# Transformer layer: two gated feed-forward blocks around three gated attention branches

A Trainium2 kernel in Tile, and a series of changes to it. Each change is traced through the code, then its result is given.

`plan()` packs all weights on the host into [128, 2048] chunks, which the SP queue loads into three `raw` slots and ScalarE and VectorE split into a float32r high part and low part (`whi`, `wlo`, four slots each; `lhi`, `llo` for two lead chunks). Every product is built on TensorE from high×high, high×low and low×high matmuls that accumulate in [128, 512] fp32 tiles of the eight-slot pool `mm`, one PSUM bank each. `ffn` runs over 11 chunks of 256 hidden columns, writes the gated result to `hh` and `hl`, and `per_token` applies the down projection and layer normalisation; the attention branches, gates and output projection lie between the two calls. The first 512 hidden columns of the second `ffn` are computed early, from the lead chunks, into `lead_ps` with the tokens on the partitions, and are transposed back in `hook_lead`. The tile framework orders conflicting reads and writes of one tile as they are coded, SP is scheduled manually, and `queue_behind` adds ordering hints for some splits.

## The inputs

The reference program's inputs, by name, type and shape:

~~~text
x: float32 [1, 256, 1024]
mem: float32 [1, 256, 1024]
ffn1_w_gate: float32 [1, 1024, 2816]
ffn1_w_up: float32 [1, 1024, 2816]
ffn1_w_down: float32 [1, 2816, 1024]
ln1_g: float32 [1, 1024]
ln1_b: float32 [1, 1024]
w_in: float32 [1, 1024, 5120]
b_in: float32 [1, 5120]
attn_sinks: float32 [1, 6]
w_mem_kv: float32 [1, 1024, 512]
b_mem_kv: float32 [1, 512]
w_proj_swa: float32 [1, 384, 1024]
w_proj_moba: float32 [1, 384, 1024]
w_proj_mem: float32 [1, 256, 1024]
w_out: float32 [1, 1024, 1024]
ln2_g: float32 [1, 1024]
ln2_b: float32 [1, 1024]
ffn2_w_gate: float32 [1, 1024, 2816]
ffn2_w_up: float32 [1, 1024, 2816]
ffn2_w_down: float32 [1, 2816, 1024]
ln3_g: float32 [1, 1024]
ln3_b: float32 [1, 1024]
~~~

## The kernel

This version passes the check below.

~~~python
from contextlib import ExitStack
import numpy as np
import concourse.bass as bass
import concourse.tile as tile
from concourse import mybir
from concourse.masks import make_identity
from concourse._compat import with_exitstack
F32 = mybir.dt.float32
F32R = mybir.dt.float32r
BF16 = mybir.dt.bfloat16
AF = mybir.ActivationFunctionType
ALU = mybir.AluOpType
AX = mybir.AxisListType
P = 128
S = 256
D = 1024
KD = D // P
DFF = 2816
NF = DFF // P
NC = NF // 2
HD = 64
ALPHA = 2.0 ** 0.25
EPS = 1e-5
FAR = 1e30
SCALE = HD ** -0.5
SLOPES = [2.0 ** (-8.0 * (i + 1) / 6) for i in range(6)]
QA, KA, VA, QB, VB, QM, GT = 0, 384, 512, 640, 1408, 1792, 2048
def plan():
    def tiles(w, c):
        return w.reshape(-1, P, c).transpose(1, 0, 2).reshape(P, -1)
    def cols(name, c0):
        return lambda d: tiles(d[name][0][:, c0 : c0 + 256], 256)
    def rows(name, r0):
        return lambda d: tiles(d[name][0][r0 : r0 + 256], D)
    def segments(r0, n, segs):
        return lambda d: tiles(np.concatenate([d["w_in"][0][r0 : r0 + n, c : c + k] for c, k in segs], axis=1),
                               sum(k for _, k in segs))
    def proj(c):
        cs = slice(c * 256, (c + 1) * 256)
        return lambda d: np.concatenate(
            [d["w_proj_swa"][0][:, cs].reshape(2, 3, 64, 256).transpose(0, 2, 1, 3).reshape(P, 768),
             tiles(d["w_proj_moba"][0][:, cs], 256), tiles(d["w_proj_mem"][0][:, cs], 256)], axis=1)
    def half(name, i):
        return lambda d: tiles(d[name][0][i * 512 : (i + 1) * 512, :512], 512)
    chunks = []
    def ffn(n):
        for c in range(NC):
            for k, w in (("g", "gate"), ("u", "up")):
                lead = n == 2 and c < 2
                chunks.append(((k, n, c), f"lead{k}" if lead and c == 0 else None,
                               half(f"ffn{n}_w_{w}", c) if lead else cols(f"ffn{n}_w_{w}", c * 256)))
        for c in range(NC):
            chunks.append((("d", n, c), None, rows(f"ffn{n}_w_down", c * 256)))
    ffn(1)
    chunks.append(("mk", None, cols("w_mem_kv", 0)))
    chunks.append(("mv", None, cols("w_mem_kv", 256)))
    chunks.append(("qa0", None, segments(0, D, [(QA, 64), (QA + 192, 64), (QA + 64, 64), (QA + 256, 64)])))
    chunks.append(("qa1", None, segments(0, D, [(QA + 128, 64), (QA + 320, 64), (KA, P)])))
    for j in range(2):
        chunks.append((f"v{j}", None, segments(j * 512, 512, [(VA, P), (VB, 384)])))
    for c in range(3):
        chunks.append((("qkb", c), None, cols("w_in", QB + c * 256)))
    chunks.append(("qm", None, cols("w_in", QM)))
    for c in range(4):
        for b in range(3):
            chunks.append((("gt", c, b), None, cols("w_in", GT + b * D + c * 256)))
        if c:
            chunks.append((("proj", c - 1), None, proj(c - 1)))
    chunks.append((("proj", 3), None, proj(3)))
    for c in range(4):
        chunks.append((("out", c), None, rows("w_out", c * 256)))
    ffn(2)
    return chunks
def vectors(d):
    b = d["b_in"][0]
    qa = b[QA : QA + 384].reshape(2, 3, 64).transpose(1, 0, 2).reshape(3, P)
    parts = [qa, b[KA : KA + P], b[QB : QB + 768], b[QM:], d["b_mem_kv"][0, :256]]
    by_partition = np.concatenate([v.reshape(-1, P) for v in parts]).T
    by_column = np.concatenate([d["attn_sinks"][0], b[VA : VA + P], b[VB : VB + 384], d["b_mem_kv"][0, 256:]])
    return by_partition, by_column[None]
class Parts(tuple):
    def __new__(cls, both):
        self = super().__new__(cls, (both[:, :, 0, :], both[:, :, 1, :]))
        self.both = both
        return self
@with_exitstack
def hybrid_layer(ctx: ExitStack, tc: tile.TileContext, a: dict, out: bass.AP):
    nc = tc.nc
    ctx.enter_context(tc.manual_schedule(engines={mybir.EngineType.SP}))
    PSUM = bass.MemoryType.PSUM
    const = ctx.enter_context(tc.tile_pool(name="const", bufs=1))
    raws = ctx.enter_context(tc.tile_pool(name="raws", bufs=3))
    parts = ctx.enter_context(tc.tile_pool(name="parts", bufs=4))
    acts = ctx.enter_context(tc.tile_pool(name="acts", bufs=1))
    work = ctx.enter_context(tc.tile_pool(name="work", bufs=6))
    tiny = ctx.enter_context(tc.tile_pool(name="tiny", bufs=2))
    mm = acc = ctx.enter_context(tc.tile_pool(name="mm", bufs=8, space=PSUM))
    def split(src, hi, lo):
        nc.scalar.copy(hi, src)
        return nc.vector.tensor_sub(lo, src, hi.bitcast(F32))
    def queue_behind(ins, others):
        for o in others:
            tc.add_manual_dep(o.ins, ins.ins.name, mybir.DependencyInfo(mybir.DependencyClass.NoSync,
                                                                        mybir.DependencyReason.DATA))
    chunks = plan()
    index = {key: i for i, (key, _, _) in enumerate(chunks)}
    raw_of, part_of, lows = {}, {}, {}
    done = {"raw": 0, "part": 0}
    def load_to(n):
        while done["raw"] <= min(n, len(chunks) - 1):
            i = done["raw"]
            raw_of[i] = raws.tile([P, 2048], F32, name="raw")
            n_ = 512 if i < 4 else 2048
            for o in range(0, 2048, n_):
                nc.sync.dma_start(out=raw_of[i][:, o : o + n_], in_=a["w"][i][:, o : o + n_])
            done["raw"] += 1
    def part_to(n):
        while done["part"] <= min(n, len(chunks) - 1):
            i = done["part"]
            load_to(i)
            raw, how = raw_of.pop(i), chunks[i][1]
            if how:
                t = "1" if how == "leadg" else "2"
                hi = acts.tile([P, 2048], F32R, name="lhi", tag="A" + t)
                lo = acts.tile([P, 2048], F32R, name="llo", tag="B" + t)
            else:
                hi = parts.tile([P, 2048], F32R, name="whi")
                lo = parts.tile([P, 2048], F32R, name="wlo")
            n_ = 512 if i < 6 or index["mk"] - 4 <= i <= index["u", 2, 3] else 2048
            lows[i] = [split(raw[:, o : o + n_], hi[:, o : o + n_], lo[:, o : o + n_]) for o in range(0, 2048, n_)]
            part_of[i] = (hi, lo)
            done["part"] += 1
    def weights(key, ahead=2):
        i = index[key]
        load_to(i + 6)
        part_to(i + ahead)
        return part_of.pop(i)
    def prepare(key):
        part_to(index[key])
    def product(ps, terms, first=True, last=True):
        n = len(terms)
        for i, ((lh, ll), (rh, rl)) in enumerate(terms):
            nc.tensor.matmul(ps, lh, rh, start=first and i == 0, stop=False)
            nc.tensor.matmul(ps, lh, rl, start=False, stop=False)
            nc.tensor.matmul(ps, ll, rh, start=False, stop=last and i == n - 1)
    def two(t, *s):
        return tuple(x[s] for x in t)
    ALL = slice(None)
    def tok(t):
        return slice(t * P, (t + 1) * P)
    def feature_tile(ps, w, col, x, n=KD):
        product(ps, [(two(w, ALL, slice(k * 256 + col, k * 256 + col + P)), two(x, ALL, k, ALL)) for k in range(n)])
    def feature_tile_2(ps, w, col, x, ks=range(KD), parts_=(0, 1)):
        for part in parts_:
            for k in ks:
                wk = w[part][:, k * 256 + col : k * 256 + col + P]
                if part == 0:
                    nc.tensor.matmul(ps, wk, x.both[:, k], start=k == 0, stop=False)
                else:
                    nc.tensor.matmul(ps[:, S:], wk, x[0][:, k], start=False, stop=k == KD - 1)
    def added(dst, ps):
        b = work.tile([P, 512], F32, name="b", tag="w")[:, :S]
        nc.scalar.copy(b, ps[:, S:])
        nc.vector.tensor_add(dst, ps[:, :S], b)
    def token_tile(ps, w, x, t):
        product(ps, [(two(x, ALL, k, tok(t)), two(w, ALL, slice(k * 256, (k + 1) * 256))) for k in range(KD)])
    raw_of.update({i: raws.tile([P, 2048], F32, name="raw") for i in range(2)})
    xT = const.tile([P, 2048], F32, name="xT", tag="X0")
    QUARTERS = [slice(i * 512, (i + 1) * 512) for i in range(4)]
    FIRST = (range(0, 1), range(1, 2), range(2, 4), range(4, 6), range(6, 8))
    for q in QUARTERS:
        nc.sync.dma_start(out=xT[:, q], in_=a["xT"][:, q])
        for i in range(2):
            nc.sync.dma_start(out=raw_of[i][:, q], in_=a["w"][i][:, q])
    done["raw"] = 2
    idle = const.tile([P, 128], BF16, name="idle")
    nc.vector.memset(idle, 0.0)
    ident = const.tile([P, P], F32, name="ident")
    make_identity(nc, ident)
    half = const.tile([P, 1], F32, name="half")
    nc.vector.memset(half, -0.5)
    def tokens_of(name):
        both = acts.tile([P, KD, 2, S], F32R, name=name, tag="xT")
        return Parts(both)
    def pair_of(name, tags):
        return tuple(acts.tile([P, KD, S], F32R, name=f"{name}{i}", tag=t) for i, t in enumerate(tags))
    def transposed(src, t, dst, pool=mm):
        for b in range(2):
            ps = pool.tile([P, 512], F32, name="ps")
            for j in range(4):
                k = 4 * b + j
                nc.tensor.transpose(ps[:, j * P : (j + 1) * P], src[:, k * P : (k + 1) * P], ident)
            last = split(ps.rearrange("p (j c) -> p j c", c=P), *two(dst, ALL, slice(4 * b, 4 * b + 4), tok(t)))
        return last
    def keep_warm(n):
        ps = mm.tile([P, 512], F32, name="ps")
        for _ in range(n):
            nc.tensor.matmul(ps[:, :P], idle, idle, start=True, stop=True)
    x0T = tokens_of("x0T")
    with tc.manual_schedule(engines={mybir.EngineType.Activation, mybir.EngineType.DVE, mybir.EngineType.PE}):
        keep_warm(44)
        first = [tuple(parts.tile([P, 2048], F32R, name=nm) for nm in ("whi", "wlo")) for _ in range(2)]
        for ks in FIRST:
            q = slice(ks.start * S, ks.stop * S)
            split(xT[:, q].rearrange("p (k s) -> p k s", s=S), *two(x0T, ALL, slice(ks.start, ks.stop), ALL))
            for i in range(2):
                split(raw_of[i][:, q], *two(first[i], ALL, q))
    for i in range(2):
        del raw_of[i]
        part_of[i] = first[i]
    done["part"] = 2
    def broadcast(t, row):
        nc.sync.dma_start(out=t, in_=row.to_broadcast([P, row.shape[-1]]))
    NB = 38
    bcol = const.tile([P, NB], F32, name="bcol")
    brow = const.tile([P, 774], F32, name="brow")
    sink, bvab, bvm = brow[:, 0:6], brow[:, 6:518], brow[:, 518:774]
    dist = {nm: const.tile([P, 384], F32, name=f"dist_{nm}") for nm in ("a", "b")}
    def biases():
        nc.sync.dma_start(out=bcol, in_=a["by_partition"])
        nc.vector.tensor_scalar(bcol[:, 12:36], bcol[:, 12:36], 0.5, None, op0=ALU.mult)
        broadcast(brow, a["by_column"])
    def distances():
        for nm, d in dist.items():
            for c0, n, base in ((0, 128, 0), (128, 256, 128)):
                e = d[:, c0 : c0 + n]
                nc.gpsimd.iota(e, pattern=[[-1, n]], base=base, channel_multiplier=1,
                               allow_small_or_imprecise_dtypes=True)
                nc.gpsimd.affine_select(e, e, pattern=[[-1, n]], compare_op=ALU.is_ge, fill=FAR, base=base,
                                        channel_multiplier=1)
                if nm == "a" and base:
                    nc.gpsimd.affine_select(e, e, pattern=[[1, n]], compare_op=ALU.is_ge, fill=FAR, base=127 - base,
                                            channel_multiplier=-1)
    def halves(name, tags):
        t = [acts.tile([P, n, S], F32R, name=f"{name}{i}", tag=tags[i]) for i, n in enumerate((12, 10))]
        return lambda k, n=1: t[0][:, k : k + n, :] if k < 12 else t[1][:, k - 12 : k - 12 + n, :]
    HALVES = ((0, 512), (512, D))
    def per_token(keys, lhs, keep, after, ahead=2, between=None, ends=HALVES):
        spans = (HALVES, ends)
        py = [[acc.tile([P, 512], F32, name="ps")[:, : c1 - c0] for c0, c1 in spans[t]] for t in range(2)]
        last_k = 2 * len(keys) - 1
        def part(c, w, t, fs=None):
            for j in range(2):
                k = 2 * c + j
                for f, (c0, c1) in enumerate(spans[t]):
                    if fs is None or f in fs:
                        product(py[t][f], [(lhs(k, t), two(w, ALL, slice(j * D + c0, j * D + c1)))],
                                first=k == 0, last=k == last_k)
        held = []
        for c, key in enumerate(keys):
            w = weights(key, ahead if c >= len(keys) - keep else 2)
            if c < len(keys) - keep:
                for t in range(2):
                    part(c, w, t)
            else:
                held.append((c, w))
        for t in range(2):
            for c, w in held[:-2]:
                part(c, w, t)
            for f in range(len(spans[t])):
                if t == 1 and f == 1 and between:
                    between()
                for c, w in held[-2:]:
                    part(c, w, t, (f,))
            after(t, [(*c, ps) for c, ps in zip(spans[t], py[t])])
    def gated(g, u):
        s = work.tile([P, 512], F32, name="s", tag="w")
        nc.scalar.activation(s, g, AF.Silu)
        h = work.tile([P, 512], F32, name="h", tag="w")
        nc.vector.scalar_tensor_tensor(h, u, 0.5, s, op0=ALU.mult, op1=ALU.mult)
        return h
    def ffn(n, x, after, start=0, hooks={}, h=None, ends=HALVES):
        hh, hl = h or (halves("hh", ("A1", "A2")), halves("hl", ("B1", "B2")))
        for c in range(start, NC):
            if c in hooks:
                hooks[c](hh, hl)
            gu = []
            ps = {}
            for ks in FIRST if n == 1 and c == 0 else [range(KD)]:
                for key in ("g", "u"):
                    if ks.start == 0:
                        ps[key] = weights((key, n, c)), [mm.tile([P, 512], F32, name="ps") for _ in range(2)]
                    if len(ks) < KD:
                        for part in range(2):
                            for j in range(2):
                                feature_tile_2(ps[key][1][j], ps[key][0], j * P, x, ks, (part,))
                    else:
                        for j in range(2):
                            feature_tile_2(ps[key][1][j], ps[key][0], j * P, x)
                    if ks.stop == KD:
                        v = work.tile([P, 512], F32, name=key, tag="w")
                        for j in range(2):
                            added(v[:, j * S : (j + 1) * S], ps[key][1][j])
                        gu.append(v)
                if ks == FIRST[1]:
                    keep_warm(20)
            split(gated(*gu).rearrange("p (j s) -> p j s", s=S), hh(2 * c, 2), hl(2 * c, 2))
        per_token([("d", n, c) for c in range(NC)],
                  lambda k, t: (hh(k)[:, 0, tok(t)], hl(k)[:, 0, tok(t)]), 3, after, ahead=1, ends=ends)
    ln = acts.tile([P, 2 * D], F32, name="ln")
    ln_g, ln_b = ln[:, 0:D], ln[:, D : 2 * D]
    def gains(n):
        broadcast(ln, a["ln"][n - 1 : n, :])
    def normalize(t, pss, resid, put, k=1.0):
        unit = min(c1 - c0 for c0, c1, _ in pss)
        st = tiny.tile([P, 4, 6], F32, name="st")[:, : D // unit, :]
        rs = []
        for c0, c1, ps in pss:
            r = work.tile([P, 512], F32, name="r", tag="w")[:, : c1 - c0]
            nc.vector.scalar_tensor_tensor(r, resid[:, t, c0:c1], k * ALPHA, ps, op0=ALU.mult, op1=ALU.add)
            for c in range(c0, c1, unit):
                nc.vector.bn_stats(st[:, c // unit, :], r[:, c - c0 : c - c0 + unit])
            rs.append((slice(c0, c1), r))
        mv = tiny.tile([P, 2], F32, name="mv")
        nc.vector.bn_aggr(mv, st)
        ve = tiny.tile([P, 1], F32, name="ve")
        nc.vector.tensor_scalar(ve, mv[:, 1:2], k * k * EPS, None, op0=ALU.add)
        rstd = tiny.tile([P, 1], F32, name="rstd")
        nc.gpsimd.tensor_tensor(rstd, ve, half, op=ALU.pow)
        for i in range(len(rs) + 1):
            if i < len(rs):
                s, r = rs[i]
                nc.vector.scalar_tensor_tensor(r, r, mv[:, 0:1], ln_g[:, s], op0=ALU.subtract, op1=ALU.mult)
            if i > 0:
                s, r = rs[i - 1]
                d, then = put(t, s, r)
                last = nc.vector.scalar_tensor_tensor(d, r, rstd, ln_b[:, s], op0=ALU.mult, op1=ALU.add)
                if then:
                    then()
        return last
    def norm_into(resid, dst, k=1.0):
        return lambda t, pss: normalize(t, pss, resid, lambda t, s, r: (dst[:, t, s], None), k)
    memT = pair_of("memT", ("C", "E"))
    x_sb = const.tile([P, 2, D], F32, name="x_sb", tag="X0")
    def hook_1(hh, hl):
        nc.sync.dma_start(out=x_sb, in_=a["x"][0].rearrange("(t p) c -> p t c", p=P))
        biases()
        distances()
    def hook_2(hh, hl):
        gains(1)
        raw = raws.tile([P, 2048], F32, name="raw")
        nc.sync.dma_start(out=raw, in_=a["memT"])
        split(raw, *(t.rearrange("p k s -> p (k s)") for t in memT))
    x1 = const.tile([P, 2, D], F32, name="x1_sb", tag="X1")
    x1T = tokens_of("x1T")
    ffn(1, x0T, norm_into(x_sb, x1), hooks={4: hook_1, 7: hook_2})
    km = tuple(const.tile([P, 2, S], F32R, name=f"km{i}") for i in range(2))
    vm = tuple(const.tile([P, 2, 256], F32R, name=f"vm{i}") for i in range(2))
    def biased(ps, bc, hi, lo):
        nc.scalar.activation(hi, ps, AF.Identity, bias=bcol[:, bc : bc + 1])
        nc.vector.scalar_tensor_tensor(lo, ps, bcol[:, bc : bc + 1], hi.bitcast(F32), op0=ALU.add, op1=ALU.subtract)
    def values(ps, bias, dst):
        n = ps.shape[-1]
        v = work.tile([P, 512], F32, name="v", tag="w")[:, :n]
        nc.vector.tensor_add(v, ps, bias)
        split(v, *dst)
    w = weights("mk", 1)
    for j in range(2):
        ps = mm.tile([P, 512], F32, name="ps")
        feature_tile(ps[:, :S], w, j * P, memT)
        biased(ps[:, :S], 36 + j, *two(km, ALL, j, ALL))
    transposed(x1[:, 0, :], 0, x1T)
    w = weights("mv", 1)
    for t in range(2):
        ps = mm.tile([P, 512], F32, name="ps")
        token_tile(ps[:, :256], w, memT, t)
        values(ps[:, :256], bvm, two(vm, ALL, t, ALL))
        if t == 0:
            transposed(x1[:, 1, :], 1, x1T)
    tb = acts.tile([P, 12, S], F32R, name="qk_b", tag="B1")
    ta = acts.tile([P, 12, S], F32R, name="qk_a", tag="B2")
    qkb = (tb[:, 0:6, :], tb[:, 6:12, :])
    qa, ka, qm = (ta[:, 0:3, :], ta[:, 3:6, :]), (ta[:, 6:7, :], ta[:, 7:8, :]), (ta[:, 8:10, :], ta[:, 10:12, :])
    vab = acts.tile([P, 2, 2, 512], F32R, name="vab", tag="A2")
    vs = {"a": tuple(vab[:, i, :, 0:128] for i in range(2)), "b": tuple(vab[:, i, :, 128:512] for i in range(2)), "m": vm}
    o_of = {"a": qa, "b": tuple(x[:, 0:3, :] for x in qkb), "m": qm}
    def tiles(key, dests):
        w = weights(key)
        for j, (bc, dst, i) in enumerate(dests):
            ps = mm.tile([P, 512], F32, name="ps")
            feature_tile(ps[:, :S], w, j * P, x1T)
            biased(ps[:, :S], bc, *two(dst, ALL, i, ALL))
    pv = []
    def v_tiles(j):
        if not pv:
            pv.extend(mm.tile([P, 512], F32, name="ps") for _ in range(2))
        w = weights(f"v{j}")
        for t in range(2):
            product(pv[t], [(two(x1T, ALL, 4 * j + kk, tok(t)), two(w, ALL, slice(kk * 512, (kk + 1) * 512)))
                            for kk in range(4)], first=j == 0, last=j == 1)
            if j == 1:
                values(pv[t], bvab, two((vab[:, 0], vab[:, 1]), ALL, t, ALL))
    HEADS = {"a": [(qa, i, s, ka, 0, i + 3 * s) for i in range(3) for s in range(2)],
             "b": [(qkb, i, s, qkb, 3 + i, 2 * i + s) for i in range(3) for s in range(2)],
             "m": [(qm, i, s, km, i, 2 * i + s) for i in range(2) for s in range(2)]}
    SPANS = {"a": ((0, 0, 128), (1, 128, 384)), "b": ((0, 0, 128), (1, 128, 384)), "m": ((0, 0, 256), (1, 256, 512))}
    probs, turned = {}, {}
    def scores(nm):
        n, w = len(HEADS[nm]), SPANS[nm][-1][-1]
        sc = acts.tile([P, n, w], F32, name=f"sc_{nm}", tag="E" if nm == "m" else "C")
        m = tiny.tile([P, 6, 2], F32, name="m")
        raw = []
        for e in range(0, n, 2):
            pair = HEADS[nm][e : e + 2]
            pss = [acc.tile([P, 512], F32, name="ps") for _ in pair]
            for t, c0, c1 in SPANS[nm]:
                for i, (a_, b_) in enumerate(((0, 0), (0, 1), (1, 0))):
                    for ps, (q, qi, s, k, ki, _) in zip(pss, pair):
                        r = slice(s * 64, (s + 1) * 64)
                        nc.tensor.matmul(ps[:, c0:c1], q[a_][r, qi, tok(t)], k[b_][r, ki, 0 : c1 - c0],
                                         start=i == 0, stop=i == 2)
            for ps, (*_, h) in zip(pss, pair):
                if nm == "m":
                    nc.vector.tensor_reduce(m[:, len(raw), :], ps.rearrange("p (t c) -> p t c", t=2), axis=AX.X, op=ALU.max)
                    raw.append(ps)
                else:
                    nc.vector.scalar_tensor_tensor(sc[:, len(raw), :], dist[nm], -SLOPES[h] / SCALE, ps[:, :w],
                                                   op0=ALU.mult, op1=ALU.add)
                    raw.append(sc[:, len(raw), :])
        if nm != "m":
            for t, c0, c1 in SPANS[nm]:
                nc.vector.tensor_reduce(m[:, :n, t], sc[:, :, c0:c1], axis=AX.X, op=ALU.max)
        ssum = tiny.tile([P, 6, 2], F32, name="ssum")
        negm = tiny.tile([P, 6, 2], F32, name="negm")
        nc.vector.tensor_scalar(negm[:, :n, :], m[:, :n, :], -SCALE, None, op0=ALU.mult)
        pairs = lambda v, t: v[:, :, t].rearrange("p (i s) -> p i s", s=2)
        sk = sink.rearrange("p (s i) -> p i s", s=2)
        if nm == "a":
            for t in range(2):
                nc.vector.scalar_tensor_tensor(pairs(negm, t), sk, -1.0, pairs(negm, t), op0=ALU.mult, op1=ALU.min)
        for e in range(n):
            for t, c0, c1 in SPANS[nm]:
                nc.scalar.activation(sc[:, e, c0:c1], raw[e][:, c0:c1], AF.Exp, bias=negm[:, e, t : t + 1],
                                     scale=SCALE, accum_out=ssum[:, e, t : t + 1])
        if nm == "a":
            es = tiny.tile([P, 6, 2], F32, name="es")
            for t in range(2):
                nc.vector.tensor_add(pairs(es, t), pairs(negm, t), sk)
            nc.scalar.activation(es, es, AF.Exp)
            nc.vector.tensor_add(ssum, ssum, es)
        rs = tiny.tile([P, 6, 2], F32, name="rs")
        nc.vector.reciprocal(rs[:, :n, :], ssum[:, :n, :])
        for e in range(n):
            for t, c0, c1 in SPANS[nm]:
                nc.vector.tensor_scalar(sc[:, e, c0:c1], sc[:, e, c0:c1], rs[:, e, t : t + 1], None, op0=ALU.mult)
        probs[nm] = sc
    def turn(nm, i):
        sc = probs[nm]
        got = []
        for cs in ((0, 256), (128, 384)) if nm == "m" else ((0, 128), (256,)):
            n = len(cs) * P
            pt = acc.tile([P, 512], F32, name="ps")
            for s in range(2):
                for j, c in enumerate(cs):
                    nc.tensor.transpose(pt[:, s * n + j * P : s * n + (j + 1) * P], sc[:, 2 * i + s, c : c + P], ident)
            p = tuple(work.tile([P, 512], F32R, name="p", tag="w")[:, : 2 * n] for _ in range(2))
            last = split(pt[:, : 2 * n], *p)
            got.append(p)
        turned[nm, i] = got
        return last
    def weigh(nm, i):
        vi = slice(0, P) if nm == "a" else slice(i * P, (i + 1) * P)
        po = acc.tile([P, 512], F32, name="ps")
        for kt, p in enumerate(turned.pop((nm, i))):
            o = po
            if p[0].shape[-1] == 256:
                o = po.rearrange("p (s t c) -> p s t c", s=2, t=2)[:, :, 1, :]
                p = tuple(x.rearrange("p (s c) -> p s c", s=2) for x in p)
            product(o, [(two(vs[nm], ALL, kt, vi), p)], first=kt == 0, last=kt == 1)
        for s in range(2):
            q = slice(s * 64, (s + 1) * 64)
            split(po[q, s * S : (s + 1) * S], *two(o_of[nm], q, i, ALL))
    gates = acts.tile([P, 2, 6, S], F32, name="gates", tag="A1")
    gate_w = {}
    def gate_chunk(c, b, js=(0, 1)):
        if js[0] == 0:
            gate_w[c, b] = weights(("gt", c, b))
        for j in js:
            ps = mm.tile([P, 512], F32, name="ps")
            k = 12 + 8 * b + 2 * c + j
            g = gates[:, c % 2, 2 * b + j, :]
            if c < 2:
                feature_tile(ps[:, :S], gate_w[c, b], j * P, x1T)
                nc.scalar.activation(g, ps[:, :S], AF.Tanh, bias=bcol[:, k : k + 1], scale=0.5)
            else:
                feature_tile_2(ps, gate_w[c, b], j * P, x1T)
                added(g, ps)
                nc.scalar.activation(g, g, AF.Tanh, bias=bcol[:, k : k + 1], scale=0.5)
    tiles("qa0", [(0, qa, 0), (1, qa, 1)])
    tiles("qa1", [(2, qa, 2), (3, ka, 0)])
    v_tiles(0)
    scores("a")
    v_tiles(1)
    tiles(("qkb", 0), [(4, qkb, 0), (5, qkb, 1)])
    gains(2)
    tiles(("qkb", 1), [(6, qkb, 2), (7, qkb, 3)])
    turn("a", 0)
    tiles(("qkb", 2), [(8, qkb, 4), (9, qkb, 5)])
    weigh("a", 0)
    turn("a", 1)
    tiles("qm", [(10, qm, 0), (11, qm, 1)])
    weigh("a", 1)
    turn("a", 2)
    gate_chunk(0, 0)
    weigh("a", 2)
    scores("b")
    gate_chunk(0, 1)
    scores("m")
    gate_chunk(0, 2)
    turn("b", 0)
    gate_chunk(1, 0)
    weigh("b", 0)
    turn_b1 = turn("b", 1)
    gate_chunk(1, 1, (0,))
    weigh("b", 1)
    turn("b", 2)
    gate_chunk(1, 1, (1,))
    weigh("b", 2)
    turn("m", 0)
    gate_chunk(1, 2, (0,))
    weigh("m", 0)
    turn("m", 1)
    gate_chunk(1, 2, (1,))
    weigh("m", 1)
    queue_behind(turn_b1, lows[index["gt", 2, 0]])
    mixed = []
    def mix(c):
        w = weights(("proj", c))
        if not mixed:
            mixed.extend(pair_of("mT", ("C", "E")))
        for j in range(2):
            ys = []
            for b, (nm, k0, n) in enumerate((("a", 0, 3), ("b", 3, 3), ("m", 6, 2))):
                ps = mm.tile([P, 512], F32, name="ps")[:, :S]
                feature_tile(ps, two(w, ALL, slice(k0 * 256, None)), j * P, o_of[nm], n=n)
                y = work.tile([P, 512], F32, name="y", tag="w")[:, :S]
                nc.vector.scalar_tensor_tensor(y, gates[:, c % 2, 2 * b + j, :], 1.0, ps, op0=ALU.add, op1=ALU.mult)
                ys.append(y)
            nc.gpsimd.tensor_add(ys[0], ys[0], ys[1])
            nc.gpsimd.tensor_add(ys[0], ys[0], ys[2])
            split(ys[0], *two(mixed, ALL, 2 * c + j, ALL))
    for c in range(4):
        if c in (1, 2):
            for b in range(3):
                gate_chunk(c + 1, b)
        mix(c)
    x2 = const.tile([P, 2, D], F32, name="x2_sb", tag="X0")
    x2T = tokens_of("x2T")
    normed = []
    def norm2(t, pss):
        normed.append(norm_into(x1, x2, 2.0)(t, pss))
    per_token([("out", c) for c in range(4)], lambda k, t: two(mixed, ALL, k, tok(t)), 3, norm2, ahead=2,
              between=lambda: transposed(x2[:, 0, :], 0, x2T, mm))
    gains(3)
    lead = [(c, key) for c in range(2) for key in ("g", "u")]
    lead_w, lead_ps = {}, {}
    for t in range(2):
        for key in ("g", "u"):
            lead_ps[key, t] = mm.tile([P, 512], F32, name="ps")
        for c, key in lead:
            if t == 0:
                lead_w[key, c] = weights((key, 2, c), 1)
            if (t, c, key) == (0, 1, "u"):
                x2T_last = transposed(x2[:, 1, :], 1, x2T, acc)
            product(lead_ps[key, t], [(two(x2T, ALL, 4 * c + k, tok(t)), two(lead_w[key, c], ALL, slice(k * 512, (k + 1) * 512)))
                                      for k in range(4)], first=c == 0, last=c == 1)
    for t, key in enumerate(("g", "u")):
        queue_behind(normed[t], lows[index[key, 2, 1]])
    lead_h = [gated(lead_ps["g", t], lead_ps["u", t]) for t in range(2)]
    h2 = (halves("hh", ("A1", "A2")), halves("hl", ("B1", "B2")))
    def hook_lead(hh, hl):
        for t in range(2):
            ps = acc.tile([P, 512], F32, name="ps")
            for j in range(4):
                nc.tensor.transpose(ps[:, j * P : (j + 1) * P], lead_h[t][:, j * P : (j + 1) * P], ident)
            split(ps.rearrange("p (j c) -> p j c", c=P), hh(0, 4)[:, :, tok(t)], hl(0, 4)[:, :, tok(t)])
    def finish(t, pss):
        def put(t, s, r):
            return r, lambda: nc.sync.dma_start(out=out[0, tok(t), s], in_=r)
        normalize(t, pss, x2, put)
    ffn(2, x2T, finish, start=2, hooks={3: hook_lead}, h=h2, ends=((0, 512), (512, 768), (768, D)))
    for key in ("g", "u"):
        queue_behind(x2T_last, lows[index[key, 2, 2]])
def kernel(**inputs):
    import concourse.bacc as _bacc
    from concourse.bass_utils import run_bass_kernel_spmd as _run
    d = {name: np.asarray(v) for name, v in inputs.items()}
    by_partition, by_column = vectors(d)
    laid_out = {
        "x": d["x"],
        "xT": d["x"][0].T.reshape(KD, P, S).transpose(1, 0, 2).reshape(P, KD * S),
        "memT": d["mem"][0].T.reshape(KD, P, S).transpose(1, 0, 2).reshape(P, KD * S),
        "w": np.stack([layout(d) for _, _, layout in plan()]),
        "by_partition": by_partition,
        "by_column": by_column,
        "ln": np.stack([np.concatenate([d[f"ln{n}_g"][0], d[f"ln{n}_b"][0]]) for n in (1, 2, 3)]),
    }
    nc = _bacc.Bacc("TRN2", target_bir_lowering=False, num_devices=1, dynamic_dma_scratch_size=1024)
    arrays, args = {}, {}
    for name, v in laid_out.items():
        v = np.ascontiguousarray(v)
        arrays[f"in_{name}_dram"] = v
        args[name] = nc.dram_tensor(f"in_{name}_dram", v.shape, mybir.dt.from_np(v.dtype), kind="ExternalInput").ap()
    out = nc.dram_tensor("out_0_dram", (1, S, D), F32, kind="ExternalOutput").ap()
    with tile.TileContext(nc) as tc:
        hybrid_layer(tc, args, out)
    r = _run(nc, [arrays], core_ids=[0])
    return r.results[0]["out_0_dram"]
~~~

## The check

Each version is built for the chip and then run in the instruction-level simulator with its race detector on. The run must end, and the outputs must be finite and agree with the reference within bounds. A version can fail by a data race (a PSUM bank conflict among them), a semaphore race, a deadlock, NaN or inf, wrong values, a read of memory that it has not written, or a refusal by the build. The simulator fills memory that was never written with NaN and refuses most reads of bytes that still belong to an earlier tile. Tile gives a tile its slot at its first write; tiles of one tag take their slots in the order in which the code first writes them, while other ready work may be reordered; a deadlock over slots is found when the kernel is built.

## Change 1, to the kernel above

~~~diff
--- before.py
+++ after.py
@@ -275,25 +275,16 @@
             if c in hooks:
                 hooks[c](hh, hl)
             gu = []
-            ps = {}
-            for ks in FIRST if n == 1 and c == 0 else [range(KD)]:
-                for key in ("g", "u"):
-                    if ks.start == 0:
-                        ps[key] = weights((key, n, c)), [mm.tile([P, 512], F32, name="ps") for _ in range(2)]
-                    if len(ks) < KD:
-                        for part in range(2):
-                            for j in range(2):
-                                feature_tile_2(ps[key][1][j], ps[key][0], j * P, x, ks, (part,))
-                    else:
-                        for j in range(2):
-                            feature_tile_2(ps[key][1][j], ps[key][0], j * P, x)
-                    if ks.stop == KD:
-                        v = work.tile([P, 512], F32, name=key, tag="w")
-                        for j in range(2):
-                            added(v[:, j * S : (j + 1) * S], ps[key][1][j])
-                        gu.append(v)
-                if ks == FIRST[1]:
-                    keep_warm(20)
+            for key in ("g", "u"):
+                w = weights((key, n, c))
+                ps = [mm.tile([P, 512], F32, name="ps") for _ in range(2)]
+                for ks in [range(i, i + 2) for i in range(0, KD, 2)] if n == 1 and c == 0 else [range(KD)]:
+                    for j in range(2):
+                        feature_tile_2(ps[j], w, j * P, x, ks)
+                v = work.tile([P, 512], F32, name=key, tag="w")
+                for j in range(2):
+                    added(v[:, j * S : (j + 1) * S], ps[j])
+                gu.append(v)
             split(gated(*gu).rearrange("p (j s) -> p j s", s=S), hh(2 * c, 2), hl(2 * c, 2))
         per_token([("d", n, c) for c in range(NC)],
                   lambda k, t: (hh(k)[:, 0, tok(t)], hl(k)[:, 0, tok(t)]), 3, after, ahead=1, ends=ends)
~~~

The change computes each ffn chunk's gate product to its end before its up product, walks the first chunk of the first ffn in pairs of k, and drops the `keep_warm(20)` call. Two things are to be checked: whether the `start` and `stop` flags of `feature_tile_2` keep one accumulation per `ps[j]` across the `ks` ranges, and whether the new first-write order of `whi`, `wlo`, `ps` and `work` tiles always finds a slot.

In the first chunk each `ps[j]` sees `ks` = 0–1, 2–3, 4–5, 6–7. Part 0 writes all 512 columns with `start=k == 0`; part 1 writes `ps[:, S:]` with `start=False`. So of the 16 matmuls on `ps[j]` only the first has a true `start`, and the only true `stop` is on the last, part 1 at k = 7. A tile is 512 fp32, 2 KiB, one bank, so the start of `ps[1]` clears no bit of `ps[0]`. Each bank holds one unbroken sum.

`first` fills two of the four `whi` and `wlo` slots, and the two `weights` calls of chunk 0 fill the rest. The fifth write comes with `weights(("g", 1, 1))` and needs chunk 0's slot, which the g matmuls traced before it release. Of eight `ps` slots `keep_warm(44)` takes one and each ffn chunk four; `added` frees them. In `work` the first writes run b, g, b, b, u, b, s, h, at most three of them live in code order in six slots, and each wait is for a reader already traced. The dropped `keep_warm(20)` tile had no reader.

Verdict: it passes the check.

Result: the version passed the check.

## Change 2, on top of change 1

~~~diff
--- before.py
+++ after.py
@@ -40,15 +40,11 @@
         return lambda d: np.concatenate(
             [d["w_proj_swa"][0][:, cs].reshape(2, 3, 64, 256).transpose(0, 2, 1, 3).reshape(P, 768),
              tiles(d["w_proj_moba"][0][:, cs], 256), tiles(d["w_proj_mem"][0][:, cs], 256)], axis=1)
-    def half(name, i):
-        return lambda d: tiles(d[name][0][i * 512 : (i + 1) * 512, :512], 512)
     chunks = []
     def ffn(n):
         for c in range(NC):
             for k, w in (("g", "gate"), ("u", "up")):
-                lead = n == 2 and c < 2
-                chunks.append(((k, n, c), f"lead{k}" if lead and c == 0 else None,
-                               half(f"ffn{n}_w_{w}", c) if lead else cols(f"ffn{n}_w_{w}", c * 256)))
+                chunks.append(((k, n, c), f"lead{k}" if (n, c) == (2, 0) else None, cols(f"ffn{n}_w_{w}", c * 256)))
         for c in range(NC):
             chunks.append((("d", n, c), None, rows(f"ffn{n}_w_down", c * 256)))
     ffn(1)
@@ -150,14 +146,11 @@
         return slice(t * P, (t + 1) * P)
     def feature_tile(ps, w, col, x, n=KD):
         product(ps, [(two(w, ALL, slice(k * 256 + col, k * 256 + col + P)), two(x, ALL, k, ALL)) for k in range(n)])
-    def feature_tile_2(ps, w, col, x, ks=range(KD), parts_=(0, 1)):
-        for part in parts_:
-            for k in ks:
-                wk = w[part][:, k * 256 + col : k * 256 + col + P]
-                if part == 0:
-                    nc.tensor.matmul(ps, wk, x.both[:, k], start=k == 0, stop=False)
-                else:
-                    nc.tensor.matmul(ps[:, S:], wk, x[0][:, k], start=False, stop=k == KD - 1)
+    def feature_tile_2(ps, w, col, x, ks=range(KD)):
+        for k in ks:
+            wh, wl = two(w, ALL, slice(k * 256 + col, k * 256 + col + P))
+            nc.tensor.matmul(ps, wh, x.both[:, k], start=k == 0, stop=False)
+            nc.tensor.matmul(ps[:, S:], wl, x[0][:, k], start=False, stop=k == KD - 1)
     def added(dst, ps):
         b = work.tile([P, 512], F32, name="b", tag="w")[:, :S]
         nc.scalar.copy(b, ps[:, S:])
@@ -467,16 +460,10 @@
         if js[0] == 0:
             gate_w[c, b] = weights(("gt", c, b))
         for j in js:
-            ps = mm.tile([P, 512], F32, name="ps")
+            ps = mm.tile([P, 512], F32, name="ps")[:, :S]
+            feature_tile(ps, gate_w[c, b], j * P, x1T)
             k = 12 + 8 * b + 2 * c + j
-            g = gates[:, c % 2, 2 * b + j, :]
-            if c < 2:
-                feature_tile(ps[:, :S], gate_w[c, b], j * P, x1T)
-                nc.scalar.activation(g, ps[:, :S], AF.Tanh, bias=bcol[:, k : k + 1], scale=0.5)
-            else:
-                feature_tile_2(ps, gate_w[c, b], j * P, x1T)
-                added(g, ps)
-                nc.scalar.activation(g, g, AF.Tanh, bias=bcol[:, k : k + 1], scale=0.5)
+            nc.scalar.activation(gates[:, c % 2, 2 * b + j, :], ps, AF.Tanh, bias=bcol[:, k : k + 1], scale=0.5)
     tiles("qa0", [(0, qa, 0), (1, qa, 1)])
     tiles("qa1", [(2, qa, 2), (3, ka, 0)])
     v_tiles(0)
@@ -553,8 +540,7 @@
                 lead_w[key, c] = weights((key, 2, c), 1)
             if (t, c, key) == (0, 1, "u"):
                 x2T_last = transposed(x2[:, 1, :], 1, x2T, acc)
-            product(lead_ps[key, t], [(two(x2T, ALL, 4 * c + k, tok(t)), two(lead_w[key, c], ALL, slice(k * 512, (k + 1) * 512)))
-                                      for k in range(4)], first=c == 0, last=c == 1)
+            token_tile(lead_ps[key, t][:, c * 256 : (c + 1) * 256], lead_w[key, c], x2T, t)
     for t, key in enumerate(("g", "u")):
         queue_behind(normed[t], lows[index[key, 2, 1]])
     lead_h = [gated(lead_ps["g", t], lead_ps["u", t]) for t in range(2)]
~~~

The change stores the lead chunks as 256 columns over all rows, reads them with `token_tile`, interleaves both parts per k in `feature_tile_2`, and computes every gate with `feature_tile`. Two things are to be checked: whether `plan()` lays out each lead chunk in the order `token_tile` reads, and whether no `start=True` in `token_tile` or `feature_tile_2` clears bits that a later accumulating matmul in that bank needs.

`cols` passes 256 columns to `tiles(w, 256)`, which puts weight rows k·128 to k·128+127 at chunk columns k·256 to k·256+255, for k = 0..7. `token_tile` takes `slice(k * 256, (k + 1) * 256)` with `two(x, ALL, k, tok(t))`, feature block k of `x2T`. All eight blocks of `tok(0)` come from `between`, those of `tok(1)` from the call at `(0, 1, "u")`, before t = 1. The blocks agree, and chunk c yields hidden columns c·256 to c·256+255, in the place `gated` reads them.

Each `lead_ps` is one bank, and its c = 0 group of 24 matmuls is complete before c = 1 starts. The Trainium skill's page "PSUM — Partial Sum Buffer" states that a start clears the bits of the whole bank and leaves the data. No later matmul writes columns 0–255 there, so they stay. In `feature_tile_2` the wide matmul with `start=k == 0` comes first and sets all 512 columns; every later one adds. Each gate tile is one `product` group in its own bank, read by `AF.Tanh`.

Verdict: it passes the check.

Result: the version passed the check.

## Change 3, to the kernel above

~~~diff
--- before.py
+++ after.py
@@ -562,8 +562,7 @@
                 lead_w[key, c] = weights((key, 2, c), 1)
             if (t, c, key) == (0, 1, "u"):
                 x2T_last = transposed(x2[:, 1, :], 1, x2T, acc)
-            product(lead_ps[key, t], [(two(x2T, ALL, 4 * c + k, tok(t)), two(lead_w[key, c], ALL, slice(k * 512, (k + 1) * 512)))
-                                      for k in range(4)], first=c == 0, last=c == 1)
+            token_tile(lead_ps[key, t][:, c * 256 : (c + 1) * 256], lead_w[key, c], x2T, t)
     for t, key in enumerate(("g", "u")):
         queue_behind(normed[t], lows[index[key, 2, 1]])
     lead_h = [gated(lead_ps["g", t], lead_ps["u", t]) for t in range(2)]
~~~

The change replaces the lead `product` call, which accumulated both chunks into all 512 columns, with a `token_tile` call that writes 256 columns of `lead_ps` per chunk. Two things are to be checked: whether the rows and columns that `half` puts in each lead chunk are those `token_tile` takes from it, and whether the `start` for `c == 1` leaves the columns finished for `c == 0` intact.

`half` still takes 512 rows and 512 columns per lead chunk, and `tiles(..., 512)` puts row block 4c + kk at chunk columns kk·512 to kk·512+511, kk = 0..3. `token_tile` cuts the same 2048 columns into eight slices of 256 and pairs slice k with feature block k of `x2T`. Slice k therefore holds row block 4c + k//2, and its weight columns are 0–255 for even k, 256–511 for odd k.

For c = 0 the features 0..7 meet row blocks 0,0,1,1,2,2,3,3, and only k = 0 fits. For c = 1 they meet 4,4,5,5,6,6,7,7, and only k = 7 fits in rows and columns. Fourteen of sixteen partial products are false, while every shape fits.

The second start falls in the same bank. By the Trainium skill's "PSUM — Partial Sum Buffer" it clears bits and not data, and nothing adds to columns 0–255 afterwards, so that place holds. `gated` then takes the false sums, and `hook_lead` puts them in `hh(0, 4)`: 512 of 2816 hidden features are wrong, and the down projection spreads them over the output.

Verdict: it gives wrong values.

Result: the version gave wrong values.

~~~text
output 0 (1, 256, 1024): relative error 2.596e-01 (under 2e-2 is asked for); farthest at (0, 142, 493): -5.08699893951416 for 4.3875579833984375
~~~

## Change 4, to the kernel above

~~~diff
--- before.py
+++ after.py
@@ -46,9 +46,7 @@
     def ffn(n):
         for c in range(NC):
             for k, w in (("g", "gate"), ("u", "up")):
-                lead = n == 2 and c < 2
-                chunks.append(((k, n, c), f"lead{k}" if lead and c == 0 else None,
-                               half(f"ffn{n}_w_{w}", c) if lead else cols(f"ffn{n}_w_{w}", c * 256)))
+                chunks.append(((k, n, c), f"lead{k}" if (n, c) == (2, 0) else None, cols(f"ffn{n}_w_{w}", c * 256)))
         for c in range(NC):
             chunks.append((("d", n, c), None, rows(f"ffn{n}_w_down", c * 256)))
     ffn(1)
~~~

The change makes `plan()` lay out every gate and up chunk of both ffns with `cols`, the first two of the second ffn included, and leaves the device code as it is. Two things are to be checked: whether the `k * 512` slices in the lead `product` match the layout of `lead_w`, and whether the `leadg` and `leadu` marks still fall on the chunks for which `part_to` allocates `lhi` and `llo`.

`cols` puts row block r of weight columns c·256 to c·256+255 at chunk columns r·256 to r·256+255, r = 0..7. The lead `product` still reads `slice(k * 512, (k + 1) * 512)` for k = 0..3 and pairs it with feature block `4 * c + k`. One slice thus holds row blocks 2k and 2k+1 of the same 256 weight columns, side by side.

Output columns 0–255 sum features 0,1,2,3 against row blocks 0,2,4,6 for c = 0, where only the first pair fits, and features 4–7 against 0,2,4,6 of weight columns 256–511 for c = 1, where none fits. Columns 256–511 get row blocks 1,3,5,7; only feature 7 against block 7 at c = 1 fits. Two of sixteen terms are right, and every slice is in range.

The mark is given for `(n, c) == (2, 0)`, the two chunks that `lead and c == 0` marked, so `part_to` gives them `lhi` and `llo` in "A1", "B1", "A2", "B2". That place holds. The false sums pass through `gated` and `hook_lead` into 512 of 2816 hidden features, so the output is wrong.

Verdict: it gives wrong values.

Result: the version gave wrong values.

~~~text
output 0 (1, 256, 1024): relative error 2.601e-01 (under 2e-2 is asked for); farthest at (0, 132, 182): -9.347968101501465 for 0.5411075353622437
~~~

## Change 5, on top of change 2

~~~diff
--- before.py
+++ after.py
@@ -79,6 +79,9 @@
         self = super().__new__(cls, (both[:, :, 0, :], both[:, :, 1, :]))
         self.both = both
         return self
+    @classmethod
+    def of(cls, tile, i, n):
+        return cls(tile[:, i : i + 2 * n, :].rearrange("p (h n) s -> p n h s", h=2))
 @with_exitstack
 def hybrid_layer(ctx: ExitStack, tc: tile.TileContext, a: dict, out: bass.AP):
     nc = tc.nc
@@ -144,23 +147,17 @@
     ALL = slice(None)
     def tok(t):
         return slice(t * P, (t + 1) * P)
-    def feature_tile(ps, w, col, x, n=KD):
-        product(ps, [(two(w, ALL, slice(k * 256 + col, k * 256 + col + P)), two(x, ALL, k, ALL)) for k in range(n)])
-    def feature_tile_2(ps, w, col, x, ks=range(KD)):
+    def feature_tile(ps, w, col, x, ks=range(KD), start=True, last=KD - 1):
+        twice = ps.unsqueeze(1).to_broadcast([P, 2, S])
         for k in ks:
             wh, wl = two(w, ALL, slice(k * 256 + col, k * 256 + col + P))
-            nc.tensor.matmul(ps, wh, x.both[:, k], start=k == 0, stop=False)
-            nc.tensor.matmul(ps[:, S:], wl, x[0][:, k], start=False, stop=k == KD - 1)
-    def added(dst, ps):
-        b = work.tile([P, 512], F32, name="b", tag="w")[:, :S]
-        nc.scalar.copy(b, ps[:, S:])
-        nc.vector.tensor_add(dst, ps[:, :S], b)
+            nc.tensor.matmul(ps, wl, x[0][:, k], start=start and k == 0, stop=False, skip_group_check=True)
+            nc.tensor.matmul(twice, wh, x.both[:, k], start=False, stop=k == last, skip_group_check=True)
     def token_tile(ps, w, x, t):
         product(ps, [(two(x, ALL, k, tok(t)), two(w, ALL, slice(k * 256, (k + 1) * 256))) for k in range(KD)])
     raw_of.update({i: raws.tile([P, 2048], F32, name="raw") for i in range(2)})
     xT = const.tile([P, 2048], F32, name="xT", tag="X0")
     QUARTERS = [slice(i * 512, (i + 1) * 512) for i in range(4)]
-    FIRST = (range(0, 1), range(1, 2), range(2, 4), range(4, 6), range(6, 8))
     for q in QUARTERS:
         nc.sync.dma_start(out=xT[:, q], in_=a["xT"][:, q])
         for i in range(2):
@@ -172,8 +169,8 @@
     make_identity(nc, ident)
     half = const.tile([P, 1], F32, name="half")
     nc.vector.memset(half, -0.5)
-    def tokens_of(name):
-        both = acts.tile([P, KD, 2, S], F32R, name=name, tag="xT")
+    def tokens_of(name, tag="xT"):
+        both = acts.tile([P, KD, 2, S], F32R, name=name, tag=tag)
         return Parts(both)
     def pair_of(name, tags):
         return tuple(acts.tile([P, KD, S], F32R, name=f"{name}{i}", tag=t) for i, t in enumerate(tags))
@@ -191,11 +188,11 @@
             nc.tensor.matmul(ps[:, :P], idle, idle, start=True, stop=True)
     x0T = tokens_of("x0T")
     with tc.manual_schedule(engines={mybir.EngineType.Activation, mybir.EngineType.DVE, mybir.EngineType.PE}):
-        keep_warm(44)
+        keep_warm(36)
         first = [tuple(parts.tile([P, 2048], F32R, name=nm) for nm in ("whi", "wlo")) for _ in range(2)]
-        for ks in FIRST:
-            q = slice(ks.start * S, ks.stop * S)
-            split(xT[:, q].rearrange("p (k s) -> p k s", s=S), *two(x0T, ALL, slice(ks.start, ks.stop), ALL))
+        for q in QUARTERS:
+            ks = slice(q.start // S, q.stop // S)
+            split(xT[:, q].rearrange("p (k s) -> p k s", s=S), *two(x0T, ALL, ks, ALL))
             for i in range(2):
                 split(raw_of[i][:, q], *two(first[i], ALL, q))
     for i in range(2):
@@ -270,14 +267,11 @@
             gu = []
             for key in ("g", "u"):
                 w = weights((key, n, c))
-                ps = [mm.tile([P, 512], F32, name="ps") for _ in range(2)]
+                ps = mm.tile([P, 512], F32, name="ps")
                 for ks in [range(i, i + 2) for i in range(0, KD, 2)] if n == 1 and c == 0 else [range(KD)]:
                     for j in range(2):
-                        feature_tile_2(ps[j], w, j * P, x, ks)
-                v = work.tile([P, 512], F32, name=key, tag="w")
-                for j in range(2):
-                    added(v[:, j * S : (j + 1) * S], ps[j])
-                gu.append(v)
+                        feature_tile(ps[:, j * S : (j + 1) * S], w, j * P, x, ks, start=j == 0)
+                gu.append(ps)
             split(gated(*gu).rearrange("p (j s) -> p j s", s=S), hh(2 * c, 2), hl(2 * c, 2))
         per_token([("d", n, c) for c in range(NC)],
                   lambda k, t: (hh(k)[:, 0, tok(t)], hl(k)[:, 0, tok(t)]), 3, after, ahead=1, ends=ends)
@@ -314,7 +308,7 @@
         return last
     def norm_into(resid, dst, k=1.0):
         return lambda t, pss: normalize(t, pss, resid, lambda t, s, r: (dst[:, t, s], None), k)
-    memT = pair_of("memT", ("C", "E"))
+    memT = tokens_of("memT", "M")
     x_sb = const.tile([P, 2, D], F32, name="x_sb", tag="X0")
     def hook_1(hh, hl):
         nc.sync.dma_start(out=x_sb, in_=a["x"][0].rearrange("(t p) c -> p t c", p=P))
@@ -324,7 +318,7 @@
         gains(1)
         raw = raws.tile([P, 2048], F32, name="raw")
         nc.sync.dma_start(out=raw, in_=a["memT"])
-        split(raw, *(t.rearrange("p k s -> p (k s)") for t in memT))
+        split(raw.rearrange("p (k s) -> p k s", s=S), *memT)
     x1 = const.tile([P, 2, D], F32, name="x1_sb", tag="X1")
     x1T = tokens_of("x1T")
     ffn(1, x0T, norm_into(x_sb, x1), hooks={4: hook_1, 7: hook_2})
@@ -353,11 +347,11 @@
             transposed(x1[:, 1, :], 1, x1T)
     tb = acts.tile([P, 12, S], F32R, name="qk_b", tag="B1")
     ta = acts.tile([P, 12, S], F32R, name="qk_a", tag="B2")
-    qkb = (tb[:, 0:6, :], tb[:, 6:12, :])
-    qa, ka, qm = (ta[:, 0:3, :], ta[:, 3:6, :]), (ta[:, 6:7, :], ta[:, 7:8, :]), (ta[:, 8:10, :], ta[:, 10:12, :])
+    qkb = Parts.of(tb, 0, 6)
+    qa, ka, qm = Parts.of(ta, 0, 3), Parts.of(ta, 6, 1), Parts.of(ta, 8, 2)
     vab = acts.tile([P, 2, 2, 512], F32R, name="vab", tag="A2")
     vs = {"a": tuple(vab[:, i, :, 0:128] for i in range(2)), "b": tuple(vab[:, i, :, 128:512] for i in range(2)), "m": vm}
-    o_of = {"a": qa, "b": tuple(x[:, 0:3, :] for x in qkb), "m": qm}
+    o_of = {"a": qa, "b": qkb, "m": qm}
     def tiles(key, dests):
         w = weights(key)
         for j, (bc, dst, i) in enumerate(dests):
@@ -510,7 +504,7 @@
             ys = []
             for b, (nm, k0, n) in enumerate((("a", 0, 3), ("b", 3, 3), ("m", 6, 2))):
                 ps = mm.tile([P, 512], F32, name="ps")[:, :S]
-                feature_tile(ps, two(w, ALL, slice(k0 * 256, None)), j * P, o_of[nm], n=n)
+                feature_tile(ps, two(w, ALL, slice(k0 * 256, None)), j * P, o_of[nm], range(n), last=n - 1)
                 y = work.tile([P, 512], F32, name="y", tag="w")[:, :S]
                 nc.vector.scalar_tensor_tensor(y, gates[:, c % 2, 2 * b + j, :], 1.0, ps, op0=ALU.add, op1=ALU.mult)
                 ys.append(y)
~~~

The change makes `feature_tile` sum both halves of `x.both` into one 256-column output through a broadcast `twice`, packs both j into one bank, and gives `memT` its own tag `M`. Two things are to be checked: whether a matmul that names each element of `ps` twice adds both products under the `start` flags given, and whether SBUF holds tag `M` beside all other pools.

`ps` arrives as 256 columns, and `ps.unsqueeze(1).to_broadcast([P, 2, S])` gives it a middle dimension of count 2 and step 0. `x.both[:, k]` streams 512 columns, 256 high and 256 low, so each fp32 element of `ps` is the target of two results of one matmul. The flags would serve: the start at j = 0, k = 0 clears the bank, and j = 1 finds clear bits. But a semaphore orders instructions, not two writes inside one, so the sum of both halves is not defined, and the build refuses a matmul output that names an element more than once. `skip_group_check=True` concerns groups, not this. `ffn(1, ...)` reaches the line at c = 0, "g", j = 0, k = 0.

The pools need, in KiB, 64 for `parts`, 24 `raws`, 12 `work`, 31 `const`, 1 `tiny` and 87 `acts`; "M" adds 16, making 235. The Trainium skill's "SBUF — State Buffer" gives 224. By this count that would be a second fault. The `twice` matmul is refused while its line is traced.

Verdict: the build refuses it.

Result: the version was refused by the build.

~~~text
AssertionError: Matmult output 0 (ps_210): the access pattern [[512, 128], [0, 2], [1, 256]] ([step, count] pairs, steps in elements) names some elements more than once. No semaphore wait can go between two writes of one instruction, and bass does not define which of them stays (an accumulating DMA loses additions). Name each element once, or split the instruction into several, each waiting for the one before to complete.
  line 577, in kernel: hybrid_layer(tc, args, out)
  line 324, in hybrid_layer: ffn(1, x0T, norm_into(x_sb, x1), hooks={4: hook_1, 7: hook_2})
  line 273, in ffn: feature_tile(ps[:, j * S : (j + 1) * S], w, j * P, x, ks, start=j == 0)
  line 155, in feature_tile: nc.tensor.matmul(twice, wh, x.both[:, k], start=False, stop=k == last, skip_group_check=True)
~~~
